# A change to a kernel

A Trainium2 kernel in raw Bass. Each change is traced through the code before it is run; then its result is given, and at the end why.

## The inputs

From the reference program:

~~~python
D_MODEL = 1024
BATCH = 1
SEQ = 512
DEPTH = 2
N_MEM = 256
N_MIXERS = 2
N_A = (DEPTH + 1) // 2
N_B = DEPTH // 2
MIX_WIDTH = D_MODEL
MEM_HEADS = 4
MEM_HEAD_DIM = MIX_WIDTH // 4 // MEM_HEADS
MEM_WIDTH = MEM_HEADS * MEM_HEAD_DIM
MIXER_WIDTH = MIX_WIDTH - MEM_WIDTH
GLA_HEADS = 4
GLA_DV = MIXER_WIDTH // GLA_HEADS
GLA_DK = GLA_DV // 2
GLA_HK = GLA_HEADS * GLA_DK
GLA_GATE_RANK = 16
GLA_GATE_TAU = 16.0
GLA_CHUNK = 64
GLA_IN = 2 * GLA_HK + MIXER_WIDTH + GLA_GATE_RANK + MEM_WIDTH + MIX_WIDTH
DIL_GROUPS = ((128, 1), (512, 4), (2048, 16))
DIL_HEADS = 6
DIL_HEAD_DIM = MIXER_WIDTH // DIL_HEADS
DIL_IN = len(DIL_GROUPS) * 3 * MIXER_WIDTH + MEM_WIDTH + MIX_WIDTH
ROPE_THETA = 500000.0
ROPE_DIM = DIL_HEAD_DIM // 4
NORM_EPS = 1e-6
CTX_LEN = 256
GRID_W = 64
HG_WIDTH = D_MODEL // 2
HG_DIM = 128
HG_HEADS = HG_WIDTH // HG_DIM
CHUNK = 64
DA_WIDTH = D_MODEL // 4
DA_HEADS = 4
DA_V = DA_WIDTH // DA_HEADS
DA_QK = DA_V // 2
Q_BLOCK = 128
FT_GROUPS = 4
def setup_inputs(seed=0):
    out = dict(first_inputs(seed))
    for name, value in second_inputs(seed + 1).items():
        if name != "x":
            out[name + "_2"] = value
    return out
def setup_inputs(seed=0):
    import zlib
    import numpy as np
    out = dict(_drawn_inputs(seed))
    spreads = {}
    factors = {'mem_norm_w': 8.0,
     'norm_w': 2.813,
     'b_gate': 2.694,
     'gla_norm_w': 5.505,
     'norm_g_2': 3.02,
     'hg_lb_logits_2': 8.0,
     'hg_onorm_2': 8.0,
     'da_subln_2': 8.0}
    for name, (base, spread) in spreads.items():
        noise = np.random.default_rng([zlib.crc32(name.encode()), seed]).standard_normal(out[name].shape)
        drawn = base * np.exp(spread * noise) if base else spread * noise
        out[name] = __import__('jax').numpy.asarray(drawn.astype(out[name].dtype))
    for name, factor in factors.items():
        out[name] = (out[name] * factor).astype(out[name].dtype)
    return out
~~~

## The kernel

This version passes the check below. Parts that the changes do not touch are left out, as marked.

~~~python
import math
import itertools
from collections import Counter
from contextlib import ExitStack
import numpy as np
import concourse.bass as bass
from concourse import mybir
F32 = mybir.dt.float32
F32R = mybir.dt.float32r
BF16 = mybir.dt.bfloat16
U16 = mybir.dt.uint16
ALU = mybir.AluOpType
# ... lines 13 to 35 left out
def shape_tables():
# ... lines 37 to 77 left out
    for r in (4, 16):
        off = np.where((qq - ss) % r == 0, 0, neg)
        dg = np.where(((qq - ss) % r == 0) & (ss <= qq), 0, neg)
        out.append(np.concatenate([off, off, off, dg], 1))
# ... lines 82 to 89 left out
class Plan:
    def __init__(self):
        self.steps, self.count = [], Counter()
    def add(self, kind, *key):
        self.count[kind] += 1
        self.steps.append((kind, self.count[kind], key))
        return self.count[kind]
# ... lines 97 to 131 left out
def interleave(jobs, width):
    live, jobs = [], list(jobs)
    while live or jobs:
        while jobs and len(live) < width:
            live.append(jobs.pop(0))
# ... lines 137 to 176 left out
def build(nc, A, out, dump=None):
    with ExitStack() as ctx:
# ... lines 179 to 229 left out
        def vec(name, at_=0, n=8):
            return VEC[:, VO[name] + at_:VO[name] + at_ + n]
# ... lines 232 to 245 left out
        P = Plan()
# ... lines 247 to 269 left out
        def proj(out_, pairs, chunk, need, until, copies, free=()):
# ... lines 271 to 274 left out
            p.n = P.count["pj1"]
            if chunk:
                wuntil[chunk.slot] = (("pj", p.n),)
            for eng, *_ in copies:
                count = copies_a if eng == "a" else copies_d
                count[0] += 1
                p.done.append(("pj_" + eng, count[0]))
# ... lines 282 to 322 left out
        def dump_now(name, ap):
            if dump is not None:
                fence()
                P.add("dump", dump(name, ap), ap, P.count["fence"])
# ... lines 327 to 392 left out
        def project_out(BRv, nb, tiles, gain, extra, wout, copy_to, need=None, after=None, taken=()):
# ... lines 394 to 397 left out
            def turned(i):
                points = []
                for a in range(0, nb, 4):
# ... lines 401 to 411 left out
                    points.append(t.done)
# ... lines 413 to 467 left out
        def prepare(H, begin=True):
            K, V, nt, b = H.K, H.V, H.nt, H.b
            for d, (k, lg, rev, order) in enumerate(H.dirs):
# ... lines 471 to 485 left out
                for a in range(0, nt, 4):
# ... lines 487 to 490 left out
                    got.append(("hp_v", m))
# ... lines 492 to 499 left out
            for g0 in range(0, len(H.steps), per):
# ... lines 501 to 504 left out
                for s_, (a, d) in enumerate(some):
# ... lines 506 to 508 left out
                    H.state[d]["last"] = ("hp_u", m)
# ... lines 510 to 515 left out
        def levels_begin(H, at_):
            i = H.outs[at_]
# ... lines 518 to 522 left out
        def levels_weigh(H, at_):
            i = H.outs[at_]
# ... lines 525 to 534 left out
        def levels_reduce(H, i):
            H.am[i] = []
            for d in range(len(H.dirs)):
# ... lines 538 to 545 left out
                H.am[i].append((ja, Am, ("hl_r", n)))
# ... lines 547 to 555 left out
        def recur(H):
            late = None
            for at_, i in enumerate(H.outs):
                levels_multiply(H, i)
                end = (late, *output(H, late)) if late is not None else None
                if at_ + 1 < len(H.outs):
                    levels_begin(H, at_ + 1)
# ... lines 563 to 567 left out
                if at_ + 1 < len(H.outs):
                    levels_weigh(H, at_ + 1)
# ... lines 570 to 576 left out
        n = P.count["fence"]
# ... lines 578 to 581 left out
        for b_ in range(4):
            r.until[b_] = (("norm_m", 2 * P.count["norm2"]),)
# ... lines 584 to 635 left out
        P.add("ld", "dm", DM, A["k_const"][:, CW["dil"][0]:CW["dil"][1]], P.count["fence"], ())
# ... lines 637 to 647 left out
        sall, sall_until = PS[:, 0:3, :], [(("norm_m", 2 * P.count["norm2"]),)]
        lring.until[0] = sall_until[0]
        qk_done, qk_until = {}, [(), ()]
        def head_project(h):
# ... lines 652 to 654 left out
            for s_ in range(3):
                w = load([(128 * gg, 128, wb[:, 2304 * gg + 768 * s_ + 128 * h:2304 * gg + 768 * s_ + 128 * h + 128])
                          for gg in range(3)], 8, 384)
                for i in range(4):
# ... lines 659 to 679 left out
                    def late(sg=sg, jg=jg, n=n, s_=s_, i=i):
# ... lines 681 to 687 left out
                        done.append(tring.until[j][0])
# ... lines 689 to 692 left out
        def head_attend(h):
            QK, V_ = qkT[h % 2], VV[h % 2]
            for i in range(4):
                n0, n1 = (1 if i == 0 else 2), i + 1
                while SB.full() or PTb.full():
                    yield
                a = Att()
                a.ns = [n0, n1, n1]
                a.nk = n0 + 2 * n1
                js, a.p, a.p_until = SB.take()
                jt, a.t, a.t_until = PTb.take()
                a.qk = [(QK[:, 0, 128 * i:128 * i + 128], QK[:, 3, 128 * (i + 1 - n0):128 * (i + 1)]),
                        (QK[:, 1, 128 * i:128 * i + 128], QK[:, 4, 0:128 * n1]),
                        (QK[:, 2, 128 * i:128 * i + 128], QK[:, 5, 0:128 * n1])]
                a.need, a.s_until = qk_done[h], sall_until[0]
                P.add("da_s", a)
                yield
                n = P.add("da_x", a)
                sall_until[0] = (("da_k", 3 * n),)
                yield
                yield
                groups = []
                for lo in range(0, a.nk, 4):
                    hi = min(a.nk, lo + 4)
                    j, tb, until = tring.take()
                    eng = eng_of(lo // 4)
                    turn_counts["t" + eng] += 1
                    m = P.add("da_t", a, n, lo, hi, tb, until, eng)
                    tring.done(j, ("da_c" + eng, turn_counts["t" + eng]))
                    groups.append(tring.until[j][0])
                SB.done(js, ("da_t", m))
                yield
                a.v = []
                for gg in range(3):
                    a.v += [V_[:, i + 1 - a.ns[gg] + j, 128 * gg:128 * gg + 128] for j in range(a.ns[gg])]
                j, ob, until = oring.take()
                m = P.add("da_o", a, n, groups, ob, until, BR2[:, i, 128 * h:128 * h + 128])
                oring.done(j, ("da_f", m))
                PTb.done(jt, ("da_o", m))
            qk_until[h % 2] = (("da_o", m),)
        gates = gate_job(lambda c: wb[:, 7168 + 512 * c:7168 + 512 * c + 512], lring, th)
        interleave([head_project(0)], 1)
        for h in range(6):
            if h < 5:
                together(head_attend(h), head_project(h + 1), 1)
            else:
                for _ in head_attend(h):
                    next(gates, None)
        fence()
        PB2 = Ring(*[SBs[i][:, 256 * j:256 * j + 256] for i in range(2) for j in range(2)])
        PT2 = Ring(*[PTbs[i][:, 256 * j:256 * j + 256] for i in range(2) for j in range(2)])
        interleave([gates] + mem_jobs(1, QM2, BR2, PB2, PT2, banks(0, 1, 2), banks(5, 6), banks(7)), 5)
        fence()
        gated = gates_applied(BR2)
        project_out(BR2, 8, range(4), lambda k: None, None, A["w_out"][1], add_x, gated)
        fence()
        dump_now("x2", X)
        FW = AR[:, 0:1024]
        P.add("ld", "fw", FW, A["final_norm_w"].rearrange("(o n) -> o n", o=1).broadcast_to([128, 1024]), P.count["fence"], ())
        for i in range(4):
            P.add("fnorm", i)
        fence()
        dump_now("x3", X)
        def residual_rows(ar, l, j, gc):
            GV = ar.get(2048).rearrange("p (c n) -> p c n", c=2)
            cl = ar.get(16)
            dg = [ar.get(128) for _ in range(2)]
            for who in range(2):
                P.add("rr_c", cl[:, 8 * who:8 * who + 8], modcol(l, j, who), gc)
                for half in range(2):
                    P.add("rr", GV[:, who, 512 * half:512 * half + 512], cl[:, 8 * who + 4 * half:8 * who + 4 * half + 4], dg, P.count["rr_c"])
            return GV, [("rr_d", (P.count["rr"] + 1) // 2), ("rr_a", P.count["rr"] // 2)]
        def scale_cols(ar, l, j, gc):
            cols = [ar.get(8) for _ in range(2)]
            for who in range(2):
                n = P.add("cols", cols[who], modcol(l, j, who), gc)
            return cols, ("cols", n)
        def add_normed(y, i, GV, need):
            P.add("an", y, xt(i), GV[:, 0 if i < 4 else 1, :], need)
        arp = con("arope").rearrange("p (c i a n) -> p c i a n", c=2, i=4, a=2)
        cs64 = con("cs64")
        RATE, FILL, MODS = ((0.7, 1.15, 1.15, 1), (0.7, 1.15, 1.15, 1)), ((0.4, 0.75), (0, 0.9)), (0.9, 0.6, 0.6, 0.9)
# ... lines 775 to 787 stand in the diff
                    a.i, a.h, a.l = i, h, l
                    a.spans, a.k0, a.nk = ([(0, 512), (512, 768)], 0, 6) if i < 4 else ([(512, 768)], 4, 2)
                    n = P.count["df_s"]
                    a.p, a.t = PAs[n % 2], PTds[n % 2]
                    f, o = h // 2, (h % 2) * 64
                    a.q = [QKT[o + 32 * m:o + 32 * m + 32, f, 128 * i:128 * i + 128] for m in range(2)]
# ... lines 794 to 812 stand in the diff
            w2 = A["w_in_2"][l]
            gc = lambda j: gcol(l, j)
            ar = Arena()
            BR = ar.get(6 * 768).rearrange("p (i n) -> p i n", i=6)
            FTT = ar.get(2 * 768).rearrange("p (f n) -> p f n", f=2)
            base = ar.at
            cols, cneed = scale_cols(ar, l, 1, gc(0))
            th = norms([Norm(xt(i), [HT3], 128 * i, cols[i // 4], modcol(l, 0, i // 4), [cneed, *xneed]) for i in range(6)])
            U = ar.get(6 * 256).rearrange("p (i n) -> p i n", i=6)
            QKT = ar.get(4 * 768).rearrange("p (f n) -> p f n", f=4)
            DV = ar.get(6 * 256).rearrange("p (i n) -> p i n", i=6)
            PAs, PTds = [ar.get(1536) for _ in range(2)], [ar.get(768) for _ in range(2)]
            early_at = ar.at
            SG, RT = Ring(*[ar.get(512) for _ in range(2)]), Ring(*[ar.get(1024) for _ in range(2)])
            PQ = ar.get(2 * 2 * 512).rearrange("p (c f n) -> p c f n", c=2, f=2)
            lring, tring = banks(0, 1, 2, 3), banks(4, 5)
            for b_ in range(4):
                lring.until[b_] = (("norm_m", 2 * P.count["norm2"]),)
            w = load(w2[:, 2560:3072], 8, 512)
            for i in range(6):
                js, sg, sg_until = SG.take()
                p = tok(hk, i, w, 0, 512, lring, th, sg, "a", free=sg_until)
                ready = p.done[0]
                if i < 4:
                    jr, rt, rt_until = RT.take()
                    n = P.add("rope_a", sg, rt, i, ready, rt_until)
                    RT.done(jr, ("rope_a", n))
                    ready = ("rope_a", n)
                j, tb, until = tring.take()
                eng = eng_of(i)
                turn_counts["q" + eng] += 1
                n = P.add("qturn", [sg[:, 128 * f:128 * f + 128] for f in range(4)], tb, until, ready, QKT[:, :, 128 * i:128 * i + 128], eng, ())
                SG.done(js, ("qturn_p", n))
                tring.done(j, ("qturn_" + eng, turn_counts["q" + eng]))
            w = load(w2[:, 3072:3584], 8, 512)
            for i in range(6):
                tok(hk, i, w, 0, 256, lring, th, DV[:, i, :], eng_of(i))
            for i in range(nt):
                tok(hk, i, w, 256, 256, lring, th, U[:, i, :], eng_of(i))
            fence()
            pq_until = ()
            for who, (n, name, tiles0, off) in enumerate(((T, "k_dft", 0, 0), (TC, "k_dftc", 4, 512))):
                if who and not both:
                    continue
                kt = n // 128
                tabs = [load_flat(A[name][:, c * kt * n:(c + 1) * kt * n], kt * n) for c in range(2)]
                ready = []
                for c in range(2):
                    v = k3(tabs[c].view, kt)
                    for f in range(2):
                        j, bk, until = lring.take()
                        p = proj_now(bk[:, 0:n], [(U[:, tiles0 + k, 128 * f:128 * f + 128], v[:, k, :]) for k in range(kt)], tabs[c], [], until,
                                     [(eng_of(f), PQ[:, c, f, 0:n], bk[:, 0:n], None)], pq_until)
                        lring.done(j, *p.done)
                        ready += p.done
                for f in range(2):
                    j, bk, until = tring.take()
                    p = proj_now(bk[:, 0:n], [(cs64[:, 128 * c:128 * c + 128], PQ[:, c, f, 0:n]) for c in range(2)], None, ready, until,
                                 [(eng_of(f), FTT[:, f, off:off + n], bk[:, 0:n], None)])
                    tring.done(j, *p.done)
                pq_until = (("pj", p.n),)
            fence()
            n = P.count["fence"]
            P.add("ld", "spill", XSP[:, 0:4096], X, n, ())
            spilled[0] += 16
            if both:
                P.add("ld", "spill", XSP[:, 4096:6144], XC, n, ())
                spilled[0] += 16
            ends, ar.at = ar.size, base
            sets = []
            for b_ in range(2):
                def get(n, b_=b_):
                    if b_:
                        return X[:, 768 * n:768 * n + 768] if n < 5 else XC[:, 768 * (n - 5):768 * (n - 4)]
                    return EX[:, 768 * n:768 * n + 768] if n < 5 else ar.get(768)
                t6 = [get(n) for n in range(7)]
                sets.append((t6[0], t6[1:3], t6[3:5], t6[5].rearrange("p (i n) -> p i n", i=6), t6[6].rearrange("p (i n) -> p i n", i=6)))
            set_until = [(), (("spill", spilled[0]),)]
            early, beside = Arena(at=early_at), Arena(at=ar.at, size=early_at)
            def late(cols):
# ... lines 893 to 900 left out
            for h in range(4):
# ... lines 902 to 906 left out
                heads.append(H)
            def project(h, prep=iter(()), prr=prr, slot=None, w2=w2, both=both, l=l, sets=sets, heads=heads, th=th, set_until=set_until):
# ... lines 909 to 935 left out
                n = P.count["hg"]
# ... lines 937 to 940 left out
                H.need += [("hl", P.count["hl"]), ("hg_k", n), ("hq", nq)] + ([] if both else [("qzero", P.count["qzero"])])
# ... lines 942 to 952 left out
                H.gneed = ("hv", P.count["hv"])
                yield from prep
            def main(h, heads=heads, set_until=set_until):
                yield from recur(heads[h])
                set_until[h % 2] = (("hoe", P.count["hoe"]), ("ho", P.count["ho"]), ("hl_p", P.count["hl2"]), ("hl_q", P.count["hl2"]))
            filling = itertools.chain(project(0), prepare(heads[0], False), project(1))
            due = [0]
            def fill(i, filling=filling, due=due, l=l):
                due[0] += FILL[l][i < 4]
                while due[0] >= 1:
                    due[0] -= 1
                    next(filling, None)
            attention_stage(l, [4, 5, 0, 1, 2, 3] if both else [0, 1, 2, 3], QKT, DV, BR, PAs, PTds, SQ, fill)
# ... lines 966 to 978 left out
            n = P.count["fence"]
# ... lines 980 to 1076 left out
            at_ = 2
            for kind, b, c in sched:
                if kind != "act" and at_ < len(work):
                    convert(*work[at_])
                    at_ += 1
# ... lines 1082 to 1108 left out
        P.add("store", P.count["fence"])
        def pe_program(e):
# ... lines 1111 to 1195 left out
            def ho(n, H, i, bk, until):
# ... lines 1197 to 1200 left out
                for d in range(len(H.dirs)):
                    if i in H.state[d]["at"]:
                        e.wait_ge(*H.state[d]["at"][i])
                        e.wait_ge(*H.q_ready[d][1])
                        pairs.append((H.q_ready[d][0][0:H.K, 128 * i:128 * i + 128], H.state[d]["sp"][:, i, :]))
# ... lines 1206 to 1230 left out
            def df_s(n, a):
# ... lines 1232 to 1236 left out
                m.then_inc(sem("df_s"))
            def df_t(n, a):
                e.wait_ge("df_w", n)
# ... lines 1240 to 1243 left out
                m.then_inc(sem("df_t"))
# ... lines 1245 to 1268 left out
            return dict(setup=setup, fence=fence, norm2=norm2, pj0=pj0, pj1=pj1, ma_s=ma_s, ma_t=ma_t, ma_o=ma_o, turn=turn_, mod_m=mod_m, mod_t=mod_t,
                        gl=gl, hp3=hp3, hp4=hp4, hl3=hl3, ho=ho, qturn=qturn, da_s=da_s, da_t=da_t, da_o=da_o, rr=rr, df_s=df_s,
                        df_t=df_t, df_o=df_o, up=up, dn=dn, dump=dumped(e))
        def act_program(e):
            def rstd(st, n, count, name, v):
                e.wait_ge(name, v)
                e.activation(st[:, n:2 * n], st[:, 0:n], ACT.Ln, scale=1.0 / count, bias=eps).then_inc(sem(name))
# ... lines 1276 to 1391 left out
            def df_x(n, a):
                st = stat(36, 8, n)
                e.wait_ge("df_t", n - 2)
# ... lines 1395 to 1399 left out
            def df_t(n, a):
                e.wait_ge("df_t", n)
# ... lines 1402 to 1437 left out
            return dict(setup=setup, fence=fence, norm1=norm1, norm2=norm2, pj1=pj1, ma_x=ma_x, ga=ga, turn=turn_, gl=gl, hp1=hp1, hp3=hp3,
                        hl1=hl1, ho=ho, qturn=qturn, da_x=da_x, da_t=da_t, fnorm=fnorm, rr=rr, an=an, df_x=df_x, df_t=df_t, df_q=df_q,
                        hg=hg, hq=hq, hl=hl, hv=hv, cv=cv, gt=gt, gt_end=gt_end, dump=dumped(e))
        def dve_program(e):
# ... lines 1442 to 1715 left out
            def df_x(n, a):
                st = stat(36, 8, n)
                e.wait_ge("df_s", n)
# ... lines 1719 to 1723 left out
            def df_w(n, a):
# ... lines 1725 to 1731 left out
                stt(p0, p0, st[:, 4:5], p1, ALU.mult, ALU.subtract).then_inc(sem("df_w"))
# ... lines 1733 to 1741 left out
            def df_f(n, a):
# ... lines 1743 to 1775 left out
            return dict(setup=setup, fence=fence, norm1=norm1, norm2=norm2, pj1=pj1, ma_x=ma_x, ma_t=ma_t, ma_f=ma_f, ga=ga, turn=turn_, mod_0=mod_0, mod_h=mod_h, mod_d=mod_d,
                        gl=gl, hp1=hp1, hp2=hp2, hp5=hp5, hl1=hl1, hl2=hl2, hl4=hl4, hoe=hoe, rope_d=rope_d, rope_a=rope_a, qturn=qturn,
                        da_x=da_x, da_t=da_t, da_o=da_o, fnorm=fnorm, rr_c=rr_c, rr=rr, cols=cols, an=an, df_x=df_x, df_w=df_w, df_o=df_o, df_q=df_q,
                        df_f=df_f, qzero=qzero, hg=hg, cv=cv, gt=gt, gt_end=gt_end, dn=dn, dump=dumped(e))
# ... lines 1780 to 1796 left out
        def sp_program(e):
# ... lines 1798 to 1814 left out
            def store(n, fences):
# ... lines 1816 to 1818 left out
                e.wait_ge("dump", 16 * P.count["dump"])
# ... lines 1820 to 1872 left out
~~~

## The check

Each version is built for the chip and then run in the instruction-level simulator with its race detector on. The run must end, and the outputs must be finite and agree with the reference within bounds. A version can fail by a data race, a semaphore race, a deadlock, NaN or inf, wrong values, a read of memory that it has not written, or a refusal by the build. The simulator fills memory that was never written with NaN and refuses most reads of bytes that still belong to an earlier tile.

## Change 1, to the kernel above

~~~diff
--- before.py
+++ after.py
@@ -775,13 +775,11 @@
         xneed = [("xc", 16)]
         spilled = [0]
         def attention_stage(l, tiles, QKT, DV, BR, PAs, PTds, SQ, fill):
-            def finish(a):
-                P.add("df_t", a)
-                fill(a.i)
+            def product(a):
                 P.add("df_o", a)
                 if a.h == 3:
                     P.add("df_q", a, SQ)
-            last, ended = None, None
+            jobs = []
             for i in tiles:
                 for h in range(4):
                     a = Att()
@@ -794,19 +792,23 @@
                     a.k = [QKT[o + 32 * m:o + 32 * m + 32, 2 + f, :] for m in range(2)]
                     a.v = [DV[:, a.k0 + j, 64 * h:64 * h + 64] for j in range(a.nk)]
                     a.o, a.rows = BR[:, i, 512 + 64 * h:576 + 64 * h], BR[:, i, 512:768]
-                    P.add("df_s", a)
-                    P.add("df_x", a)
-                    fill(i)
-                    P.add("df_w", a)
-                    if last:
-                        finish(last)
-                    fill(i)
-                    if ended:
-                        P.add("df_f", ended)
-                    ended = last if last and last.h == 3 else None
-                    last = a
-            finish(last)
-            P.add("df_f", last)
+                    jobs.append(a)
+            for at_ in range(len(jobs) + 2):
+                if at_ < len(jobs):
+                    P.add("df_s", jobs[at_])
+                    P.add("df_x", jobs[at_])
+                fill(jobs[min(at_, len(jobs) - 1)].i)
+                if at_ >= 2:
+                    product(jobs[at_ - 2])
+                    fill(jobs[at_ - 2].i)
+                if 1 <= at_ <= len(jobs):
+                    P.add("df_t", jobs[at_ - 1])
+                if at_ < len(jobs):
+                    P.add("df_w", jobs[at_])
+                if at_ >= 3 and jobs[at_ - 3].h == 3:
+                    P.add("df_f", jobs[at_ - 3])
+                fill(jobs[min(at_, len(jobs) - 1)].i)
+            P.add("df_f", jobs[-1])
         for l in range(2):
             both = l == 0
             nt = 6 if both else 4
~~~

### Trace

1. The hunks.
 - Hunk 1, helper: `finish` (`df_t`, `fill`, `df_o`, optional `df_q`) becomes `product` (`df_o`, optional `df_q`). `df_t` moves out and one `fill` moves to the caller.
 - Hunk 1, state: `last, ended` becomes a list `jobs`.
 - Hunk 2, loop body: the `P.add("df_s", a)` that followed the construction of `a` is replaced by `jobs.append(a)`. All `Att` objects are now built before any step is added.
 - Hunk 2, new loop over `at_`: `df_s`, `df_x` of job `at_`; `df_o`/`df_q` of `at_-2`; `df_t` of `at_-1`; `df_w` of `at_`; `df_f` of `at_-3` when its head is 3. A last `df_f` follows. Touched: `PAs`, `PTds`, `BR`, `SQ`, the statistics, the `df_*` semaphores, and the placing of `fill`.

2. Step counts. With l = 0 there are 6 tiles of 4 heads, so 24 jobs and `at_` runs 0 to 25. `df_s`, `df_x` and `df_w` are added for `at_` 0..23, `df_t` for 1..24, and `df_o` for 2..25, giving 24 each. `df_q` comes for jobs 3, 7, ..., 23, giving 6. `df_f` comes in the loop at `at_` = 6, 10, 14, 18, 22 (jobs 3, 7, 11, 15, 19); `at_` = 25 looks at job 22, whose head is 2. The final `P.add("df_f", jobs[-1])` covers job 23, giving 6. With l = 1 there are 16 jobs and the same pattern. Each kind is added in job order, so a handler's count `n` still names the same job. Closed.

3. Can the new order deadlock? For the n-th job (counting from 1), one trip is:
 - PE: `df_s` n, `df_o` n-2, `df_t` n-1.
 - ACT: `df_x` n, then the copy `df_t` n-1. The dictionaries list `df_t` for PE and ACT but not for DVE.
 - DVE: `df_x` n, `df_o` n-2, `df_w` n.
 DVE's `e.wait_ge("df_s", n)` is met by the first PE step. ACT's `e.wait_ge("df_t", n - 2)` is met by PE's `df_t` of the trip before. PE's `e.wait_ge("df_w", n)`, called with n-1, is met by DVE's `df_w` of the trip before. ACT's `e.wait_ge("df_t", n)`, called with n-1, is met by PE in this trip. No printed wait points forward round a cycle. The bodies of `df_s` and `df_o`, with their PSUM guards, are left out, so nothing more can be said of them.

4. Which buffers do the jobs hold? The constructor still has:
 `n = P.count["df_s"]`
 `a.p, a.t = PAs[n % 2], PTds[n % 2]`
 Before the change, `P.add("df_s", a)` ran inside the same loop body. `Plan.add` does `self.count[kind] += 1`, so `n` was 0, 1, 2, 3 and the slots alternated. Now no `df_s` is added until the whole list exists. For l = 0, `n` is 0 for job 0, job 1, job 12 and job 23. Every job therefore holds `PAs[0]` and `PTds[0]`. For l = 1 the count is 24 throughout, so slot 0 again. `PAs[1]` and `PTds[1]` are never used. Whether the waits still suffice with one slot is the question.

5. `a.p` in slot 0, first trips.
 - `at_` = 0: PE `df_s` 1. DVE `df_x` 1 waits for it. `df_x` on ACT is the step between the scores and the weighting; `df_w` 1 on DVE then writes the weighted difference in place, as in `stt(p0, p0, st[:, 4:5], p1, ALU.mult, ALU.subtract).then_inc(sem("df_w"))`.
 - `at_` = 1: PE `df_s` 2, then `df_t` 1 after `e.wait_ge("df_w", n)` with n = 1. `df_t` transposes the weights of job 0, which that `stt` left in its p0.
 - `at_` = 1 on ACT: `df_x` 2 carries `e.wait_ge("df_t", n - 2)`, that is `df_t` >= 0, true from the start.
 ACT's exponentials for job 1 go into `a.p`, now the same `PAs[0]`. The bodies of the two handlers are partly left out, but the guard fits this reading: a writer of a two-slot buffer waits for the transpose two jobs back.

6. Does another chain order PE `df_t` 1 before ACT `df_x` 2? ACT needs `df_s` 2, through DVE's statistics. On PE `df_s` 2 stands before `df_t` 1, so its completion says nothing of `df_t` 1. DVE's `df_x` 2 stands after `df_w` 1 in its program, so the old weights are finished, but their reader on PE need not be. In the reverse direction, `df_t` 1 waits for `df_w` 1, and PE's own earlier steps are `df_s` 2 and nothing later; neither needs ACT `df_x` 2. So the read of `PAs[0]` by TensorE and the write by ScalarE are unordered both ways. The Trainium skill's architecture page says the engines run in parallel and synchronize only through semaphores, and that unsynchronised access to the same memory is a real hazard.

7. A middle trip confirms it. At `at_` = 9 (n = 10), ACT `df_x` 10 waits for `df_t` >= 8. PE's `df_t` 9 is queued in this trip, after `df_s` 10 and `df_o` 8. `df_o` 8 needs ACT's copy of transpose 8, which ACT issued at `at_` = 8, before `df_x` 10. Nothing makes ACT wait for transpose 9 or makes PE wait for `df_x` 10. The last overlap is at `at_` = 23: `df_x` 24 against `df_t` 23. At `at_` = 24 no `df_x` is added.
 With alternating slots the same guard would have sufficed: `df_x` 10 would write the slot of job 8, released by `df_t` 8.

8. `a.t` in slot 0. ACT's copy of `df_t` n-1 writes `PTds[0]`, and PE's `df_o` n-2 reads it. In a trip PE does `df_o` n-2 and then `df_t` n-1, and ACT's copy waits for the `df_t` count n-1. The TensorE page states that matmuls start and complete in program order, so the reader is finished before that count arrives. The single slot does no harm here.

9. Remaining places. `df_q` of a head-3 job follows its `df_o`, and `df_f` comes a trip later, so the row sums keep their order. The statistics use `stat(36, 8, n)`; its rotation depth is left out. `fill` is now called 2(N+2)+N = 3N+4 times against 3N before; `next(filling, None)` tolerates an exhausted iterator, and a few earlier calls only move steps forward. No tile grows.

10. Weighing. The counts balance and no printed wait closes a cycle. The slot index, though, is read from a counter that no longer moves while jobs are built, so ScalarE's next probabilities and TensorE's transpose of the previous ones share `PAs[0]` with only a two-job-old guard between them. The missing order holds on every schedule and first appears at the second job of layer 0. Wrong weights could follow where ACT wins, but the race detector meets the unordered pair first. The forecast is a data race on `PAs[0]`.

Verdict before the run: it fails with a data race (chance of passing: 3 in 100).

### Result

The version failed with a data race.

~~~text
RaceCondition: Single-core race (core 0)
READ(AR_61) without proper synchronization with prior op WRITE(AR_61) which is DVE instruction #1218, but this READ is only synchronized with DVE instructions through #1211.
Prior Instruction I-18311 : DVE TensorScalarPtr wait:S[s_df_r]>=4 out=[dt.float32@AR_61_set+12304:[[25014, 128], [1, 256]]] in=[dt.float32@AR_61_set+12304:[[25014, 128], [1, 256]], dt.float32@STAT_54_set+300:[[512, 128], [1, 1]], dt.float32@AR_61_set+13072:[[25014, 128], [1, 256]]] op0=AluOpType.mult reverse0=False op1=AluOpType.subtract reverse1=False apply_transpose=False is_tensor_scalar_addr=False is_scalar_tensor_tensor=True is_tensor_tensor_scan=False negate_second_output=False  update:S[s_df_w]++1
Current Instruction I-3528 :  PE Matmult wait:S[s_df_w]>=1 out=[dt.float32@PS_set+2048:[[4096, 128], [1, 128]]] in=[dt.float32@CON_49_set:[[1544, 128], [1, 128]], dt.float32@AR_61_set+12304:[[25014, 128], [1, 128]]] start_tensor_calc=True stop_tensor_calc=True is_transpose=True tile_size=(128, 128) tile_position=(0, 0) 
~~~

## Trying a fix

Steps 4 and 6 found the shared `PAs[0]`; the detector names another pair on it. PE's transpose waiting for `s_df_w>=1` is `df_t` 1, reading AR_61+12304. DVE #1218 is `df_w` 2's `stt`, writing there; the wait covers DVE only through #1211. Slots must alternate by job.

~~~diff
--- before.py
+++ after.py
@@ -786,5 +786,5 @@
                     a.i, a.h, a.l = i, h, l
                     a.spans, a.k0, a.nk = ([(0, 512), (512, 768)], 0, 6) if i < 4 else ([(512, 768)], 4, 2)
-                    n = P.count["df_s"]
+                    n = len(jobs)
                     a.p, a.t = PAs[n % 2], PTds[n % 2]
                     f, o = h // 2, (h % 2) * 64
~~~

`len(jobs)` is 0, 1, 2 and on while the list is built, so neighbouring jobs again take different slots. The wait of `df_x` n for `df_t` n-2 then frees the right `PAs`, and PE order frees `PTds`. No count or space changes. The remaining risk is a fault hidden so far: `df_o` now trails `df_x` by two jobs, and the rotation of the statistics and the PSUM guards are left out. Chance of passing: 85 in 100.

The patched version passed the check.

The patched version passed the check; it was not run on a chip. The patch cures the fault: the two slots alternate again, no wait is added, and the order of steps from change 1 stays. It gives nothing up. That the #1218 write is `df_w` 2 is likely rather than shown, since the handler's `s_df_r` wait is left out. The forecast's doubts about statistics and PSUM guards brought no failure.

## Why change 1 failed

The rule comes from the code: a guard two jobs old, `e.wait_ge("df_t", n - 2)`, needs at least two slots taken in turn. Before the change, `P.add("df_s", a)` ran between constructions and moved the counter that picks the slot. A chip could be harmed: the Trainium skill's architecture page calls unsynchronised access to the same memory across engines a real hazard, and the transpose could take another job's weights.

The trace in hindsight. Step 4 decided it, and the result settles the doubt it left about one slot.

Steps 5, 6 and 10 name ScalarE's `df_x` 2 as the conflicting writer. The message names a DVE write in the same slot instead, likely the later in-place weighting of job 2. Step 10's "the race detector meets the unordered pair first" did not hold for its ScalarE pair, which rested on the left-out body of `df_x` and is not reported.

Step 6's "PE's own earlier steps are `df_s` 2 and nothing later" overlooks `fill`: with `FILL` at 0.4 for tile 4, the third call, before `df_t` 1, brings `due` to 1.2 and takes one step from `filling`, whose body is left out. The message shows that this did not supply the missing order.

Step 7, "The last overlap is at `at_` = 23", is true of layer 0 only; layer 1 has 16 jobs, ending with `df_x` 40 against `df_t` 39. Step 9, "`df_f` comes a trip later", fails for the last job: its `df_q` comes in the last trip (25 in layer 0, 17 in layer 1), and the closing `df_f` follows right after the loop.

To carry over. When a loop that both builds jobs and adds their steps is split in two, check each slot index taken from a step counter, since it stops advancing during construction while the waits still assume alternating slots.
